# A change to a kernel

A Trainium2 kernel in Tile for eight cores. Each change is traced through the code before it is run; then its result is given, and at the end why.

## The inputs

From the reference program:

~~~python
D_MODEL = 1024
BATCH = 1
SEQ = 1024
DEPTH = 1
CTX_LEN = 256
GRID_W = 64
MIX_WIDTH = D_MODEL
POOL_WIDTH = MIX_WIDTH // 2
POOL_GROUPS = 4
POOL_GROUP_W = POOL_WIDTH // POOL_GROUPS
POOL_WINDOWS = (2, 4, 8, 16)
GLA_WIDTH = MIX_WIDTH - POOL_WIDTH
GLA_HEADS = 4
GLA_DV = GLA_WIDTH // GLA_HEADS
GLA_DK = GLA_DV // 2
GLA_QK = GLA_HEADS * GLA_DK
GATE_RANK = 16
GATE_NORM = 16.0
CHUNK = 32
N_EXPERTS = 16
N_GROUPS = 4
EXPERTS_PER_GROUP = N_EXPERTS // N_GROUPS
TOP_K = 2
D_EXPERT = D_MODEL // 2
MOE_BLOCK = 128
N_MOD = 6
EPS = 1e-6
IN_SPLITS = (POOL_WIDTH, POOL_WIDTH + GLA_QK, POOL_WIDTH + 2 * GLA_QK,
             POOL_WIDTH + 2 * GLA_QK + GLA_WIDTH, POOL_WIDTH + 2 * GLA_QK + 2 * GLA_WIDTH)
IN_WIDTH = IN_SPLITS[-1] + 2 * GATE_RANK
kernel_name = "hybrid_pool_gla_moe_prefix_dit"
_drawn_inputs = setup_float32
def setup_float32(seed: int = 0) -> dict:
    key = jax.random.key(0)
    ks = jax.random.split(key, 22)
    nrm = lambda kk, shape, scale: scale * jax.random.normal(kk, shape, jnp.float32)
    return {
        "x": nrm(ks[0], (BATCH, SEQ, D_MODEL), 1.0),
        "c": nrm(ks[1], (BATCH, D_MODEL), 1.0),
        "ctx": nrm(ks[2], (BATCH, CTX_LEN, D_MODEL), 1.0),
        "c_ctx": nrm(ks[3], (D_MODEL,), 1.0),
        "w_mod": nrm(ks[4], (DEPTH, D_MODEL, N_MOD * D_MODEL), 0.5 * D_MODEL ** -0.5),
        "b_mod": nrm(ks[5], (DEPTH, N_MOD * D_MODEL), 0.02),
        "norm1": 1.0 + nrm(ks[6], (DEPTH, D_MODEL), 0.05),
        "norm2": 1.0 + nrm(ks[7], (DEPTH, D_MODEL), 0.05),
        "w_in": nrm(ks[8], (DEPTH, D_MODEL, IN_WIDTH), D_MODEL ** -0.5),
        "w_gk2": nrm(ks[9], (DEPTH, 2, GATE_RANK, GLA_QK), GATE_RANK ** -0.5),
        "b_gk": nrm(ks[10], (DEPTH, 2, GLA_QK), 0.5),
        "w_pool": nrm(ks[11], (DEPTH, POOL_GROUPS, POOL_GROUP_W, POOL_GROUP_W), POOL_GROUP_W ** -0.5),
        "pool_scale": 1.0 + nrm(ks[12], (DEPTH, POOL_WIDTH), 0.1),
        "gla_gain": 1.0 + nrm(ks[13], (DEPTH, GLA_DV), 0.05),
        "w_out": nrm(ks[14], (DEPTH, MIX_WIDTH, D_MODEL), MIX_WIDTH ** -0.5),
        "w_router": nrm(ks[15], (D_MODEL, N_EXPERTS), D_MODEL ** -0.5),
        "router_bias": nrm(ks[16], (N_EXPERTS,), 0.01),
        "w1": nrm(ks[17], (DEPTH, N_EXPERTS, D_MODEL, D_EXPERT), D_MODEL ** -0.5),
        "w3": nrm(ks[18], (DEPTH, N_EXPERTS, D_MODEL, D_EXPERT), D_MODEL ** -0.5),
        "w2": nrm(ks[19], (DEPTH, N_EXPERTS, D_EXPERT, D_MODEL), D_EXPERT ** -0.5),
        "norm_f": 1.0 + nrm(ks[20], (D_MODEL,), 0.05),
    }
def setup_float32(seed=0):
    import zlib
    import numpy as np
    out = dict(_drawn_inputs(seed))
    spreads = {}
    factors = {'ctx': 4.025, 'c_ctx': 4.714, 'gla_gain': 3.256}
    for name, (base, spread) in spreads.items():
        noise = np.random.default_rng([zlib.crc32(name.encode()), seed]).standard_normal(out[name].shape)
        drawn = base * np.exp(spread * noise) if base else spread * noise
        out[name] = __import__('jax').numpy.asarray(drawn.astype(out[name].dtype))
    for name, factor in factors.items():
        out[name] = (out[name] * factor).astype(out[name].dtype)
    return out
def setup_inputs():
    return {k: jnp.asarray(v).astype(jnp.bfloat16) for k, v in setup_float32(0).items()}
~~~

## The kernel

This version passes the check below. Parts that the changes do not touch are left out, as marked.

~~~python
import numpy as np
import ml_dtypes
from concourse import mybir, bass
from concourse.libnrt import PhysicalAddress, get_dma_mask_from_physical, logical_to_physical_core_id
ALL = ("core_a", "core_b", "hbm")
GRP = [list(range(8))]
BF = mybir.dt.bfloat16
F32 = mybir.dt.float32
OP = mybir.AluOpType
AF = mybir.ActivationFunctionType
AX = mybir.AxisListType
CAP = 40
GROUPS = ((0, 16), (16, 16), (32, 8))
NJ = len(GROUPS)
WINDOWS = (2, 4, 8, 16)
BIG = 1e30
def input_shard_spec():
    return {
        "x": (None, ALL, None),
        "ctx": (None, ALL, None),
# ... lines 21 to 33 left out
def _tables():
# ... lines 35 to 37 left out
    ident = np.eye(128)
    kt = np.zeros((128, 2, 4, 128))
    qt = np.zeros((128, 2, 128))
    for d in range(2):
        cum = (s <= i) if d == 0 else (s >= i)
        for c in range(4):
# ... lines 44 to 46 left out
            kt[:, d, c, :] = kk * valid[None, :]
            cols = slice(32 * c, 32 * c + 32)
            qt[:, d, cols] = cum[:, cols].astype(float) - ref[:, None]
# ... lines 50 to 52 left out
    early = np.concatenate([ident, np.ones((128, 128))], 1)
    late = np.concatenate([
        kst.reshape(128, -1), kt.reshape(128, -1), qt.reshape(128, -1), mask.reshape(128, -1), iota], 1)
# ... lines 56 to 58 left out
    for g, w in enumerate(WINDOWS):
# ... lines 60 to 67 left out
    return early.astype(bf), late.astype(bf), rows.reshape(8, 128, -1).astype(bf), cols.reshape(128, -1).astype(bf)
def kernel(tc, ins, outs):
    nc = tc.nc
    V, A, T, G, S = nc.vector, nc.scalar, nc.tensor, nc.gpsimd, nc.sync
# ... lines 72 to 77 left out
    def bc(ap, shape):
        return ap.to_broadcast(shape)
    def after(load, inst):
        tc.add_manual_dep(load.ins, inst.ins.name,
                          mybir.DependencyInfo(mybir.DependencyClass.Sync, mybir.DependencyReason.DATA),
# ... lines 83 to 91 stand in the diff
        m2g = rx.tile([128, 8, 32], F32, name="m2g")
        kvr = rx.tile([128, 8, 2, 2, 33], BF, name="kvr")
        snr = rx.tile([128, 8, 2, 32], BF, name="snr")
        ug = rx.tile([128, 8, 512], BF, name="ug")
        xrecv = [rx.tile([128, 8, 4 * NS], BF, name=f"xrecv{i}") for i in range(2)]
# ... lines 97 to 118 stand in the diff
        sload(vp[56:64, :], ins["norm2"][0, :].rearrange("(a p) -> a p", p=128), G)
        sload(vp[64:68, :], ins["pool_scale"][0, :].rearrange("(a p) -> a p", p=128), G)
        winQK = sb.tile([128, 8, 512], BF, tag="W0", name="winQK")
        def load_win(lo, hi, tag, nm):
            t = winQK[:, :, lo - 512:hi - 512] if tag == "W0" else sb.tile([128, 8, hi - lo], BF, tag=tag, name="win" + nm)
            return t, sload(t[:], ins["w_in"][0, :, lo:hi].rearrange("(k p) f -> p k f", p=128))
        winR, _ = load_win(2048, 2080, "WR", "R")
        w2g = sb.tile([33, 512], BF, name="w2g")
        V.memset(w2g[:], 0.0)
        sload(w2g[0:16, 0:256], ins["w_gk2"][0, 0, :, :], G)
        sload(w2g[16:32, 256:512], ins["w_gk2"][0, 1, :, :], G)
        sload(w2g[32:33, :], ins["b_gk"][:, :, :].rearrange("o n k -> o (n k)"), G)
        winK, _ = load_win(768, 1024, "W0", "K")
        late = sb.tile([128, late_np.shape[1]], BF, name="late")
        KST = late[:, 0:256].rearrange("p (d f) -> p d f", d=2)
        KT = late[:, 256:1280].rearrange("p (d f) -> p d f", d=2)
        QT = late[:, 1280:1536].rearrange("p (d f) -> p d f", d=2)
        MASK = late[:, 1536:1792].rearrange("p (d f) -> p d f", d=2)
# ... lines 137 to 140 left out
        onesf = sb.tile([128, 128], F32, name="onesf")
        V.memset(onesf[:], 1.0)
# ... lines 143 to 149 left out
        rowt = sb.tile([128, 64], BF, name="rowt")
        colt = sb.tile([128, 5, 128], BF, name="colt")
        gainb = sb.tile([128, 128], BF, name="gainb")
# ... lines 153 to 159 stand in the diff
        sload(late[:, 0:256], late_d[:, 0:256])
        pid = S.partition_id()
        sload(rowt[:], rows_d[bass.ds(pid, 1), :, :].rearrange("o p f -> (o p) f"))
        sload(colt[:], cols_d[:, :].rearrange("p (g f) -> p g f", g=5))
        winU, _ = load_win(0, 512, "W2", "U")
        winQ, _ = load_win(512, 768, "W0", "Q")
        sload(late[:, 256:], late_d[:, 256:])
        sload(gainb[:], ins["gla_gain"][0:1, :].to_broadcast([128, 128]))
        sload(rbias[:], ins["router_bias"][:].rearrange("(o e) -> o e", o=1).to_broadcast([128, 16]))
        winG, gates["kv"] = load_win(1536, 2048, "W3", "G")
        sload(wpool[:], ins["w_pool"][0, :, :, :].rearrange("g c d -> c g d"))
# ... lines 171 to 177 stand in the diff
                                        *[y[:] for ys in yrt for y in ys]]) as cc:
            free = list(cc.sems)
            def gather(dst, src_, pat, mode):
                r = free.pop(0)
                inc = cc.remote_dma_broadcast_einops(dst, src_, remote_sem=r, **{mode: pat})
# ... lines 183 to 188 stand in the diff
            V.tensor_scalar(csb[:], cs[:], 0.5, None, OP.mult)
            pc = bank([128, 2], F32)
            T.matmul(pc[:], csb[:], ident[0:2, 0:2], start=True, stop=True)
            cT = sb.tile([128, 2], BF, name="cT")
            V.tensor_copy(cT[:], pc[:])
            pm1 = bank([128, 16, 2])
            for c in range(16):
                T.matmul(pm1[:, c, :], wm1[:, c * 128:(c + 1) * 128], cT[:], start=True, stop=True)
# ... lines 197 to 209 stand in the diff
                r = sb.tile([128, width], F32, name=nm)
                G.tensor_tensor(r[:], m[:], mhalf[:, 0:width], OP.pow)
                return r
            junk = wk.tile([128, 1024], BF, tag="junk", name="junk")
            ss = sb.tile([128, 2], F32, name="ss")
            V.memset(ss[:], 1.0)
            A.activation(junk[:], xt[:], AF.Square, accum_out=ss[:, 0:1])
            junk2 = wk.tile([32, 1024], BF, tag="junk2", name="junk2")
            V.scalar_tensor_tensor(junk2[:], ct[:], 1.0, ct[:], OP.mult, OP.mult, accum_out=ss[0:32, 1:2])
            rs1 = rstd_of(ss[:], 1024.0, 2, "rs1")
            xn = sb.tile([128, 1024], BF, tag="xn", name="xn")
# ... lines 221 to 237 stand in the diff
            mB = sb.tile([128, 8, 2], F32, name="mB")
            b1 = bc(bm[:, 0:16].rearrange("p (a o) -> p a o", o=1), [128, 16, 2])
            n1p = wk.tile([128, 8, 2], F32, name="n1p")
            V.scalar_tensor_tensor(n1p[:], b1[:, 8:16, :], 1.0, bc(n1T.rearrange("p (a o) -> p a o", o=1), [128, 8, 2]), OP.add, OP.mult)
            V.tensor_tensor(mA[:], m1r[:, 8:16, :], bc(n1T.rearrange("p (a o) -> p a o", o=1), [128, 8, 2]), OP.mult)
            V.tensor_tensor(mA[:], mA[:], n1p[:], OP.add)
            V.tensor_tensor(mB[:], m1r[:, 0:8, :], b1[:, 0:8, :], OP.add)
# ... lines 245 to 263 stand in the diff
            T.matmul(plc[:], rT[:, 128:160], w2g[:], start=True, stop=True)
            spx = sb.tile([128, 512], BF, name="spx")
# ... lines 266 to 272 stand in the diff
                T.matmul(pkx[:], hTk[k][:, 0:128], winK[:, k, :], start=(k == 0), stop=(k == 7))
            for k in range(8):
                T.matmul(pkc[:], hTk[k][:, 128:160], winK[:, k, :], start=(k == 0), stop=(k == 7))
            kvs = sb.tile([128, 8, 2, 2, 33], BF, name="kvs")
            kvw = kvs[:].rearrange("p (a q) x d c -> p x d a q c", a=2)
            ptot = bank([128, 2, 4])
            for x_, (sp, n) in enumerate(((spx, 128), (spc, 32))):
                for c4 in range(4):
                    T.matmul(ptot[:, x_, c4:c4 + 1], sp[:, c4 * 128:(c4 + 1) * 128], ones[0:n, 0:1], start=True, stop=True)
            khs = []
            for x_, (n, sp, pk_) in enumerate(((128, spx, pkx), (32, spc, pkc))):
# ... lines 284 to 286 left out
                ek = wk.tile([n, 2, 256], BF, tag=("ea0", "ek1")[x_], name=f"ek{x_}")
                A.activation(ek[:], pe[:], AF.Exp, scale=-1.0 / 16.0)
                kh = wk.tile([n, 2, 256], BF, tag=("ea1", "kh1")[x_], name=f"kh{x_}")
                V.tensor_tensor(kh[:], ek[:], bc(pk_[:].rearrange("p (o f) -> p o f", o=1), [n, 2, 256]), OP.mult)
                khs.append(kh)
            for x_ in range(2):
                A.activation(kvw[:, x_, :, :, :, 32],
                             bc(ptot[:, x_, :].rearrange("p (d a o) -> p d a o", d=2, o=1), [128, 2, 2, 4]), AF.Exp, scale=-1.0 / 16.0)
            pvx = bank([128, 512])
            pvc = bank([32, 512])
            for k in range(8):
                T.matmul(pvx[:], hTk[k][:, 0:128], winV[:, k, :], start=(k == 0), stop=(k == 7))
            for k in range(8):
                T.matmul(pvc[:], hTk[k][:, 128:160], winV[:, k, :], start=(k == 0), stop=(k == 7))
            vx = sb.tile([128, 512], BF, name="vx")
            vc = sb.tile([32, 512], BF, name="vc")
            V.tensor_copy(vx[:], pvx[:])
            A.copy(vc[:], pvc[:])
            for x_, vv in enumerate((vx, vc)):
                pk = bank([128, 4, 128])
                for c4 in range(4):
                    d, pair = c4 // 2, c4 % 2
# ... lines 309 to 321 stand in the diff
            for m in range(4):
                wq = (winQ, winK)[m // 2]
                for k in range(8):
                    T.matmul(pqk[:, m, :], wq[:, k, (m % 2) * 128:(m % 2) * 128 + 128], hTk[k][:, 0:128], start=(k == 0), stop=(k == 7))
            qT = sb.tile([128, 2, 128], BF, name="qT")
# ... lines 327 to 332 stand in the diff
            sns = sb.tile([128, 8, 2, 32], BF, name="sns")
            sf = sb.tile([128, 2, 8, 32], F32, name="sf")
            order = [list(range(8)), list(range(7, -1, -1))]
            prev = [kvr[:, order[d][0], 1, d, 0:32] for d in range(2)]
            for i in range(1, 8):
                for d in range(2):
                    n = order[d][i]
                    o = sst_[d][i % 2][:] if i < 7 else sf[:, d, order[d][0], :]
                    V.scalar_tensor_tensor(o, prev[d], af[:, n, 2 + d:3 + d], kvr[:, n, 1, d, 0:32], OP.mult, OP.add)
                    prev[d] = o
            for i in range(7):
                for d in range(2):
                    n = order[d][i]
                    o = sf[:, d, order[d][i + 1], :]
                    V.scalar_tensor_tensor(o, prev[d], af[:, n, d:d + 1], kvr[:, n, 0, d, 0:32], OP.mult, OP.add)
                    prev[d] = o
# ... lines 349 to 364 stand in the diff
            w13s = []
            wtag = ("W0", "W1", "W2", "W3")
            thg = wk.tile([128, 512], F32, tag="f2k", name="thg")
            A.activation(thg[:], pg[:], AF.Tanh, scale=0.5)
            sg = wk.tile([128, 512], F32, tag="f2k2", name="sg")
            V.scalar_tensor_tensor(sg[:], thg[:], 1.0, pg[:], OP.add, OP.mult)
            gate = sb.tile([128, 4, 128], BF, name="gate")
            V.scalar_tensor_tensor(gate[:], sg[:].rearrange("p (h f) -> p h f", h=4), 0.5,
                                   bc(gainb[:].rearrange("p (o f) -> p o f", o=1), [128, 4, 128]), OP.mult, OP.mult)
            pm2 = bank([128, 32])
            for c in range(32):
                T.matmul(pm2[:, c:c + 1], wm2[:, c * 128:(c + 1) * 128], cT[:, 0:1], start=True, stop=True)
# ... lines 377 to 426 stand in the diff
                for pair in range(2):
                    h = 2 * pair + par
                    V.scalar_tensor_tensor(gl[:, h, :], po[par][:, pair, :], rso[:, h:h + 1], gate[:, h, :], OP.mult, OP.mult)
            mixP = sb.tile([128, 4, 128], BF, name="mixP")
            mixG = sb.tile([128, 4, 128], BF, name="mixG")
            pp = bank([128, 4, 128])
            for g in range(4):
                for j in range(8):
                    T.matmul(pp[:, g, :], rowm[:, (g * 8 + j) * 2:(g * 8 + j) * 2 + 2, :].rearrange("p a b -> p (a b)"),
                             ug[:, j, g * 128:(g + 1) * 128], start=(j == 0), stop=(j == 7))
            pr1 = sb.tile([128, 4, 128], BF, name="pr1")
            A.copy(pr1[:], pp[:])
            pp2 = bank([128, 4, 128])
            for g in range(4):
                T.matmul(pp2[:, g, :], u[:, g * 128:(g + 1) * 128], negi[:], start=True, stop=False)
                T.matmul(pp2[:, g, :], pr1[:, g, :], colt[:, g, :], start=False, stop=True)
# ... lines 443 to 447 left out
            for g in range(4):
                A.activation(mixP[:, g, :], pm[:, g, :], AF.Copy, scale=psT[:, g:g + 1])
            pgl = bank([128, 4, 128], BF)
# ... lines 451 to 457 stand in the diff
                    t = sb.tile([128, 8, 512], BF, tag=wtag[2 * e + i], name=f"{nm}s{e}")
                    ld = sload(t[:], ins[nm][0, e, :, :].rearrange("(k p) f -> p k f", p=128))
                    if e == 1:
                        gates.setdefault("x", ld)
                    w13s.append(t)
                t = sb.tile([128, 4, 1024], BF, tag=("wm2", "rowm")[e], name=f"w2s{e}")
                sload(t[:], ins["w2"][0, e, :, :].rearrange("(k p) f -> p k f", p=128))
                w2s.append(t)
            sload(normfb[:], ins["norm_f"][:].rearrange("(o e) -> o e", o=1).to_broadcast([128, 1024]))
            m2v = sb.tile([128, 32], F32, name="m2v")
            V.tensor_reduce(m2v[:], m2g[:].rearrange("p r f -> p f r"), AX.X, OP.add)
            V.tensor_tensor(m2v[:], m2v[:], bm[:, 16:48], OP.add)
            gx1, sx2, gx2 = m2v[:, 0:8], m2v[:, 8:16], m2v[:, 24:32]
            A2 = sb.tile([128, 8], F32, name="A2")
            V.scalar_tensor_tensor(A2[:], m2v[:, 16:24], 1.0, n2T, OP.add, OP.mult)
# ... lines 473 to 475 left out
            V.tensor_tensor(wr2[:], wrf[:], bc(A2[:].rearrange("p (k o) -> p k o", o=1), [128, 8, 16]), OP.mult)
# ... lines 477 to 482 left out
            T.matmul(plbb[:], onesf[0:1, :], lbr[:], start=True, stop=True)
            lb = sb.tile([128, 16], F32, name="lb")
# ... lines 485 to 503 stand in the diff
            for hf in range(2):
                for kk in range(4):
                    dch = hf * 4 + kk
                    V.scalar_tensor_tensor(x2T[hf][:, kk, :], py[hf][:, kk, :], gx1[:, dch:dch + 1], xT[:, dch, :], OP.mult, OP.add)
                A.activation(sq[hf][:], x2T[hf][:], AF.Square)
                A.copy(x2b[hf][:], x2T[hf][:])
# ... lines 510 to 515 left out
            rs2 = rstd_of(pss[:], 1024.0, 1, "rs2")
            x2n = [sb.tile([128, 512], BF, name=f"x2n{i}") for i in range(2)]
            pxt = [bank([128, 512], BF, name=f"pxt{i}") for i in range(2)]
            for k in range(8):
                T.transpose(pxt[k // 4][:, (k % 4) * 128:(k % 4 + 1) * 128], x2b[k // 4][:, k % 4, :], ident)
            for hf in range(2):
                A.activation(x2n[hf][:], pxt[hf][:], AF.Copy, scale=rs2[:, 0:1])
            z = wk.tile([128, 16], F32, name="z")
            V.scalar_tensor_tensor(z[:], plg[:], rs2[:, 0:1], lb[:], OP.mult, OP.add)
            s0 = wk.tile([128, 4, 4], F32, name="s0")
            A.activation(s0[:].rearrange("p a b -> p (a b)"), z[:], AF.Tanh, scale=0.5)
            sbz = sb.tile([128, 4, 4], F32, name="sbz")
            V.scalar_tensor_tensor(sbz[:], s0[:], 0.5, rb5[:], OP.mult, OP.add)
            prs = wk.tile([128, 4, 6], F32, name="prs")
            V.tensor_tensor(prs[:, :, 0:3], sbz[:, :, 0:3], sbz[:, :, 1:4], OP.add)
            V.tensor_tensor(prs[:, :, 3:5], sbz[:, :, 0:2], sbz[:, :, 2:4], OP.add)
            V.tensor_tensor(prs[:, :, 5:6], sbz[:, :, 0:1], sbz[:, :, 3:4], OP.add)
            gsc = wk.tile([128, 4], F32, name="gsc")
            V.tensor_reduce(gsc[:], prs[:], AX.X, OP.max)
            gmax = wk.tile([128, 1], F32, name="gmax")
            V.tensor_reduce(gmax[:], gsc[:], AX.X, OP.max)
            gew = wk.tile([128, 4], F32, name="gew")
            V.scalar_tensor_tensor(gew[:], gsc[:], gmax[:, 0:1], w4[:], OP.is_ge, OP.mult)
            wmax = wk.tile([128, 1], F32, name="wmax")
            V.tensor_reduce(wmax[:], gew[:], AX.X, OP.max)
            gm = wk.tile([128, 4, 1], F32, name="gm")
            V.tensor_scalar(gm[:, :, 0], gew[:], wmax[:, 0:1], -BIG, OP.not_equal, OP.mult)
            gs = wk.tile([128, 4, 1], F32, name="gs")
            V.tensor_scalar(gs[:, :, 0], gew[:], wmax[:, 0:1], None, OP.is_equal)
            v16 = wk.tile([128, 4, 4], F32, name="v16")
            V.tensor_tensor(v16[:], sbz[:], bc(gm[:], [128, 4, 4]), OP.add)
            m8 = wk.tile([128, 8], F32, name="m8")
            V.max(m8[:], v16[:].rearrange("p a b -> p (a b)"))
            V.tensor_copy(rp[:, 0:2], m8[:, 0:2])
            vr = wk.tile([128, 4, 4], F32, name="vr")
            V.match_replace(vr[:].rearrange("p a b -> p (a b)"), rp[:], v16[:].rearrange("p a b -> p (a b)"), BIG)
# ... lines 552 to 557 stand in the diff
            V.scalar_tensor_tensor(posm[:], ppos[:], 1.0, self_, OP.add, OP.mult)
            P = [sb.tile([128, 8, CAP], BF, tag=f"kt{b}", name=f"P{b}") for b in range(2)]
# ... lines 560 to 565 stand in the diff
                    k = hf * 4 + kk
                    for b in range(2):
                        pd = bank([128, 4, NS])
                        T.matmul(pd[:].rearrange("p a b -> p (a b)"), x2n[hf][:, kk * 128:(kk + 1) * 128],
                                 P[b][:].rearrange("p e f -> p (e f)"), start=True, stop=True)
                        dst = xsend[hf][:, b * 4:b * 4 + 4, kk * NS:(kk + 1) * NS]
                        if b == 0:
                            V.tensor_scalar(dst, pd[:], A2[:, k:k + 1], sx2[:, k:k + 1], OP.mult, OP.add)
                        else:
                            xi = A.activation(dst, pd[:], AF.Identity, bias=sx2[:, k:k + 1], scale=A2[:, k:k + 1])
# ... lines 576 to 581 stand in the diff
            V.tensor_tensor(wsel[:], s1_[:], self_, OP.mult)
            wsum = wk.tile([128, 1], F32, name="wsum")
            V.tensor_reduce(wsum[:], wsel[:], AX.X, OP.add)
            wrec = wk.tile([128, 1], F32, name="wrec")
            V.reciprocal(wrec[:], wsum[:])
            wn = sb.tile([128, 16], BF, name="wn")
            V.tensor_scalar(wn[:], wsel[:], wrec[:, 0:1], None, OP.mult)
            PT = []
            for e in range(2):
                for j, (c0, n) in enumerate(GROUPS):
                    pw = sb.tile([128, 8, n], BF, name=f"Pw{e}{j}")
                    for b in range(2):
                        V.tensor_tensor(pw[:, b * 4:b * 4 + 4, :], P[b][:].rearrange("p (r e) c -> p e r c", e=2)[:, e, :, c0:c0 + n],
                                        bc(wn[:].rearrange("p (r e a) -> p e r a", e=2, a=1)[:, e, b * 4:b * 4 + 4, :], [128, 4, n]), OP.mult)
                    ppt = bank([8 * n, 128], BF)
                    T.transpose(ppt[:], pw[:].rearrange("p r a -> p (r a)"), ident)
# ... lines 598 to 603 stand in the diff
                for hc in range(4):
                    p1 = bank([128, 8, CAP])
# ... lines 606 to 610 left out
                    s1 = wk.tile([128, 8, CAP], BF, name=f"s1{hc % 2}")
                    A.activation(s1[:], p1[:], AF.Silu)
                    for j, (c0, n) in enumerate(GROUPS):
                        V.tensor_tensor(hTt[j][:, hc], s1[:, :, c0:c0 + n], p3[:, :, c0:c0 + n], OP.mult)
                for j, (c0, n) in enumerate(GROUPS):
                    ysend = sb.tile([8 * n, 1024], BF, tag=f"ys{j}", name=f"ysend{e}{j}")
                    for hf in range(2):
                        pyy = bank([8 * n, 512])
                        for hc in range(4):
# ... lines 620 to 649 stand in the diff
                def phys(q):
                    return logical_to_physical_core_id(base + q, arm.node_id_4)
                me = int(arm) % 128
# ... lines 653 to 664 stand in the diff
~~~

## The check

Each version is built for the chip and then run in the instruction-level simulator with its race detector on. The run must end, and the outputs must be finite and agree with the reference within bounds. A version can fail by a data race, a semaphore race, a deadlock, NaN or inf, wrong values, a read of memory that it has not written, or a refusal by the build. The simulator fills memory that was never written with NaN and refuses most reads of bytes that still belong to an earlier tile. Tile gives a tile its slot at its first write; tiles of one tag take their slots in the order in which the code first writes them, while other ready work may be reordered; a deadlock over slots is found when the kernel is built.

## Change 1, to the kernel above

~~~diff
--- before.py
+++ after.py
@@ -83,9 +83,13 @@
                           reason="load issue order")
     NS = 2 * CAP
     with tc.sbuf_pool(name="rx", bufs=1) as rx, tc.sbuf_pool(name="sb", bufs=1) as sb, \
-            tc.sbuf_pool(name="wk", bufs=1) as wk, tc.psum_pool(name="ps", bufs=8) as ps:
+            tc.sbuf_pool(name="wk", bufs=1) as wk, tc.psum_pool(name="ps", bufs=8) as ps, tc.manual_schedule():
         def bank(shape, dt=F32, name="bank"):
             return ps.tile(shape, dt, tag="b", name=name)
+        def warmup(n):
+            w = bank([128, 256], name="wb")
+            for _ in range(n):
+                T.matmul(w[:], ident, early[:], start=True, stop=True)
         def sload(dst, src, eng=None):
             return (eng or S).dma_start(out=dst, in_=src)
         m1g = rx.tile([128, 8, 32], F32, name="m1g")
@@ -97,22 +101,22 @@
         yrt = [[rx.tile([8 * n, 1024], BF, name=f"yrecv{i}{c0}") for c0, n in GROUPS] for i in range(2)]
         warm = sb.tile([1, 2], F32, name="warm")
         V.memset(warm[:], 0.0)
-        def preload(func):
-            A.activation(warm[:, 1:2], warm[:, 0:1], func)
+        def preload(func, src=None):
+            A.activation(warm[:, 1:2], warm[:, 0:1] if src is None else src, func)
         preload(AF.Tanh)
         cp = sb.tile([2, 128], BF, name="cp")
         sload(cp[0:1, :], ins["c"][:, :])
         sload(cp[1:2, :], ins["c_ctx"][:].rearrange("(o p) -> o p", o=1), A)
+        xt = sb.tile([128, 1024], BF, name="xt")
+        sload(xt[:], ins["x"][0, :, :])
         wm1 = sb.tile([128, 2048], BF, tag="wm1", name="wm1")
         sload(wm1[:], ins["w_mod"][0, :, 0:2048])
+        ct = sb.tile([32, 1024], BF, name="ct")
+        sload(ct[:], ins["ctx"][0, :, :], A)
         early = sb.tile([128, 256], BF, name="early")
         sload(early[:], early_d[:, :], A)
         ident = early[:, 0:128]
         ones = early[:, 128:256]
-        xt = sb.tile([128, 1024], BF, name="xt")
-        sload(xt[:], ins["x"][0, :, :])
-        ct = sb.tile([32, 1024], BF, name="ct")
-        sload(ct[:], ins["ctx"][0, :, :], A)
         vp = sb.tile([68, 128], BF, name="vp")
         sload(vp[0:48, :], ins["b_mod"][0, :].rearrange("(a p) -> a p", p=128), G)
         sload(vp[48:56, :], ins["norm1"][0, :].rearrange("(a p) -> a p", p=128), G)
@@ -153,7 +157,7 @@
         wpool = sb.tile([128, 4, 128], BF, name="wpool")
         wr = sb.tile([128, 8, 16], BF, name="wr")
         rbias = sb.tile([128, 16], BF, name="rbias")
-        wout = sb.tile([128, 8, 1024], BF, tag="wout", name="wout")
+        wouth = [sb.tile([128, 8, 512], BF, tag=f"og{i}", name=f"wout{i}") for i in range(2)]
         normfb = sb.tile([128, 1024], BF, name="normfb")
         winV, ld = load_win(1024, 1536, "W1", "V")
         gates["m1"] = ld
@@ -171,7 +175,7 @@
         sload(wm2[:], ins["w_mod"][0, :, 2048:6144])
         sload(wr[:], ins["w_router"][:, :].rearrange("(k p) f -> p k f", p=128))
         for q in range(4):
-            ld = sload(wout[:, :, q * 256:(q + 1) * 256], ins["w_out"][0, :, q * 256:(q + 1) * 256].rearrange("(k p) f -> p k f", p=128))
+            ld = sload(wouth[q // 2][:, :, (q % 2) * 256:(q % 2 + 1) * 256], ins["w_out"][0, :, q * 256:(q + 1) * 256].rearrange("(k p) f -> p k f", p=128))
             gates.setdefault("m2", ld)
         with tc.collective(replica_groups=GRP, sems=7 + 2 * NJ,
                            shared_outs=[m1g[:], m2g[:], kvr[:], snr[:], ug[:], xrecv[0][:], xrecv[1][:],
@@ -183,6 +187,7 @@
                 cc.wait_inc(r, inc, acquire=[dst])
             th0 = wk.tile([2, 128], F32, name="th0")
             A.activation(th0[:], cp[:], AF.Tanh, scale=0.5)
+            preload(AF.Softplus, th0[0:1, 0:1])
             cs = wk.tile([2, 128], F32, name="cs")
             V.scalar_tensor_tensor(cs[:], th0[:], 1.0, cp[:], OP.add, OP.mult)
             csb = wk.tile([2, 128], BF, name="csb")
@@ -197,13 +202,7 @@
             m1 = sb.tile([128, 32], F32, name="m1")
             m1i = V.tensor_copy(m1[:], pm1[:].rearrange("p a b -> p (a b)"))
             after(gates["m1"], m1i)
-            preload(AF.Softplus)
             gather(m1g[:], m1[:], "R p f -> S p R f", "repeat")
-            pv = bank([128, 68], F32)
-            T.matmul(pv[:], vp[:], ident[0:68, 0:68], start=True, stop=True)
-            vT = sb.tile([128, 68], F32, name="vT")
-            V.tensor_copy(vT[:], pv[:])
-            bm, n1T, n2T, psT = vT[:, 0:48], vT[:, 48:56], vT[:, 56:64], vT[:, 64:68]
             def rstd_of(ss, n, width, nm):
                 m = wk.tile([128, width], F32, name=nm + "_m")
                 V.tensor_scalar(m[:], ss, 1.0 / n, 1e-6, OP.mult, OP.add)
@@ -221,17 +220,21 @@
             V.tensor_scalar(xn[:], xt[:], rs1[:, 0:1], None, OP.mult)
             cn = sb.tile([32, 1024], BF, tag="cn", name="cn")
             V.tensor_scalar(cn[:], ct[:], rs1[0:32, 1:2], None, OP.mult)
-            px = bank([128, 8, 128], BF)
-            for k in range(8):
-                T.transpose(px[:, k, :], xn[:, k * 128:(k + 1) * 128], ident)
-            pcx = bank([128, 8, 32], BF)
-            for k in range(8):
-                T.transpose(pcx[:, k, :], cn[:, k * 128:(k + 1) * 128], ident[0:32, 0:32])
+            warmup(10)
+            px = [bank([128, 4, 160], BF, name=f"px{i}") for i in range(2)]
+            for k in range(8):
+                T.transpose(px[k % 2][:, k // 2, 0:128], xn[:, k * 128:(k + 1) * 128], ident)
+            for k in range(8):
+                T.transpose(px[k % 2][:, k // 2, 128:160], cn[:, k * 128:(k + 1) * 128], ident[0:32, 0:32])
+            pv = bank([128, 68], F32)
+            T.matmul(pv[:], vp[:], ident[0:68, 0:68], start=True, stop=True)
+            vT = sb.tile([128, 68], F32, name="vT")
+            V.tensor_copy(vT[:], pv[:])
+            bm, n1T, n2T, psT = vT[:, 0:48], vT[:, 48:56], vT[:, 56:64], vT[:, 64:68]
             pxr = bank([128, 8, 128], BF)
             for k in range(8):
                 T.transpose(pxr[:, k, :], xt[:, k * 128:(k + 1) * 128], ident)
-            xT = sb.tile([128, 8, 128], BF, name="xT")
-            V.tensor_copy(xT[:], pxr[:])
+            warmup(16)
             m1r = wk.tile([128, 16, 2], F32, name="m1r")
             V.tensor_reduce(m1r[:].rearrange("p a b -> p (a b)"), m1g[:].rearrange("p r f -> p f r"), AX.X, OP.add)
             mA = sb.tile([128, 8, 2], F32, name="mA")
@@ -245,19 +248,21 @@
             hTk = []
             for k in range(8):
                 h = sb.tile([128, 160], BF, name=f"hT{k}")
-                if k % 2 == 0:
-                    V.tensor_scalar(h[:, 0:128], px[:, k, :], mA[:, k, 0:1], mB[:, k, 0:1], OP.mult, OP.add)
-                    V.tensor_scalar(h[:, 128:160], pcx[:, k, :], mA[:, k, 1:2], mB[:, k, 1:2], OP.mult, OP.add)
-                else:
-                    A.activation(h[:, 0:128], px[:, k, :], AF.Identity, bias=mB[:, k, 0:1], scale=mA[:, k, 0:1])
-                    A.activation(h[:, 128:160], pcx[:, k, :], AF.Identity, bias=mB[:, k, 1:2], scale=mA[:, k, 1:2])
+                pk_ = px[k % 2][:, k // 2, :]
+                for v, sl in enumerate((slice(0, 128), slice(128, 160))):
+                    if k % 2 == 0:
+                        V.tensor_scalar(h[:, sl], pk_[:, sl], mA[:, k, v:v + 1], mB[:, k, v:v + 1], OP.mult, OP.add)
+                    else:
+                        A.activation(h[:, sl], pk_[:, sl], AF.Identity, bias=mB[:, k, v:v + 1], scale=mA[:, k, v:v + 1])
                 hTk.append(h)
             pr = bank([32, 160])
             for k in range(8):
                 T.matmul(pr[:], winR[:, k, :], hTk[k][:], start=(k == 0), stop=(k == 7))
             rT = sb.tile([33, 160], BF, name="rT")
             V.memset(rT[32:33, :], 1.0)
+            xT = sb.tile([128, 8, 128], BF, name="xT")
             V.tensor_copy(rT[0:32, :], pr[:])
+            V.tensor_copy(xT[:], pxr[:])
             plx = bank([128, 512])
             T.matmul(plx[:], rT[:, 0:128], w2g[:], start=True, stop=True)
             plc = bank([32, 512])
@@ -266,7 +271,13 @@
             spc = sb.tile([32, 512], BF, name="spc")
             A.activation(spx[:], plx[:], AF.Softplus, scale=-1.0)
             A.activation(spc[:], plc[:], AF.Softplus, scale=-1.0)
-            preload(AF.Exp)
+            preload(AF.Exp, spc[0:1, 0:1])
+            rowm = sb.tile([128, 64, 64], BF, tag="rowm", name="rowm")
+            def row_matrices(g):
+                G.tensor_tensor(rowm[:, g * 16:g * 16 + 16, :], bc(colt[:, 4:5, 0:64], [128, 16, 64]),
+                                bc(rowt[:, g * 16:g * 16 + 16].rearrange("p (a o) -> p a o", o=1), [128, 16, 64]), OP.mult)
+            for g in range(2):
+                row_matrices(g)
             pkc = bank([32, 256])
             pkx = bank([128, 256])
             for k in range(8):
@@ -309,13 +320,12 @@
                     for par in range(2):
                         h = pair * 2 + par
                         T.matmul(pk[64 * par:64 * par + 64, c4, :], khs[x_][:, d, h * 64:h * 64 + 64], vv[:, h * 128:(h + 1) * 128], start=True, stop=True)
-                for d in range(2):
-                    dst = kvw[:, x_, d, :, :, 0:32]
-                    sr = pk[:, 2 * d:2 * d + 2, :].rearrange("p a (q c) -> p a q c", q=4)
-                    if d == 0:
-                        V.tensor_copy(dst, sr)
-                    else:
-                        kvi = A.copy(dst, sr)
+                dst = kvs[:, :, x_, :, 0:32].rearrange("p s d c -> p d s c")
+                sr = pk[:].rearrange("p (d a) (q c) -> p d (a q) c", d=2, c=32)
+                if x_ == 0:
+                    V.tensor_copy(dst, sr)
+                else:
+                    kvi = A.copy(dst, sr)
             after(gates["kv"], kvi)
             gather(kvr[:].rearrange("p r x d c -> p r (x d c)"), kvs[:].rearrange("p r x d c -> p r (x d c)"), "R p S f -> S p R f", "rearrange")
             pqk = bank([128, 4, 128])
@@ -327,6 +337,33 @@
             kT = sb.tile([128, 2, 128], BF, name="kT")
             A.activation(qT[:], pqk[:, 0:2, :], AF.Copy, scale=0.125)
             V.tensor_copy(kT[:], pqk[:, 2:4, :])
+            negi = sb.tile([128, 128], BF, name="negi")
+            V.tensor_scalar(negi[:], ident, -1.0, None, OP.mult)
+            pu = bank([128, 512])
+            for k in range(8):
+                T.matmul(pu[:], hTk[k][:, 0:128], winU[:, k, :], start=(k == 0), stop=(k == 7))
+            u = sb.tile([128, 512], BF, name="u")
+            A.copy(u[:], pu[:])
+            row_matrices(2)
+            row_matrices(3)
+            kts, qts = [], []
+            for c4 in range(4):
+                d, pair = c4 // 2, c4 % 2
+                pa = bank([128, 512])
+                pb = bank([128, 256])
+                T.matmul(pa[:], spx[:, c4 * 128:(c4 + 1) * 128], KT[:, d, :], start=True, stop=True)
+                T.matmul(pb[:, 0:128], spx[:, c4 * 128:(c4 + 1) * 128], QT[:, d, :], start=True, stop=True)
+                T.matmul(pb[:, 128:256], spx[:, c4 * 128:(c4 + 1) * 128], MASK[:, d, :], start=True, stop=True)
+                ea = wk.tile([128, 4, 128], BF, name=f"ea{c4 % 2}")
+                eb = wk.tile([128, 2, 128], BF, name=f"eb{c4 % 2}")
+                A.activation(ea[:], pa[:].rearrange("p (c f) -> p c f", c=4), AF.Exp, scale=-1.0 / 16.0)
+                A.activation(eb[:], pb[:].rearrange("p (c f) -> p c f", c=2), AF.Exp, scale=-1.0 / 16.0)
+                kt = sb.tile([128, 4, 128], BF, name=f"kt{c4}")
+                qt = sb.tile([128, 2, 128], BF, name=f"qt{c4}")
+                V.tensor_tensor(kt[:], ea[:], bc(kT[:, pair:pair + 1, :], [128, 4, 128]), OP.mult)
+                V.tensor_tensor(qt[:], eb[:], bc(qT[:, pair:pair + 1, :], [128, 2, 128]), OP.mult)
+                kts.append(kt)
+                qts.append(qt)
             af = sb.tile([128, 8, 4], F32, name="af")
             V.tensor_copy(af[:], kvr[:].rearrange("p r x d c -> p r (x d) c")[:, :, :, 32])
             sst_ = [[sb.tile([128, 32], F32, name=f"st{d}{i}") for i in range(2)] for d in range(2)]
@@ -349,16 +386,19 @@
             A.copy(sns[:, :, 0, :], sf[:, 0])
             V.tensor_copy(sns[:, :, 1, :], sf[:, 1])
             gather(snr[:].rearrange("p r d c -> p r (d c)"), sns[:].rearrange("p r d c -> p r (d c)"), "R p S f -> S p R f", "rearrange")
-            rowm = sb.tile([128, 64, 64], BF, tag="rowm", name="rowm")
-            G.tensor_tensor(rowm[:], bc(colt[:, 4:5, 0:64], [128, 64, 64]), bc(rowt[:].rearrange("p (a o) -> p a o", o=1), [128, 64, 64]), OP.mult)
-            negi = sb.tile([128, 128], BF, name="negi")
-            V.tensor_scalar(negi[:], ident, -1.0, None, OP.mult)
-            pu = bank([128, 512])
-            for k in range(8):
-                T.matmul(pu[:], hTk[k][:, 0:128], winU[:, k, :], start=(k == 0), stop=(k == 7))
-            u = sb.tile([128, 512], BF, name="u")
-            A.copy(u[:], pu[:])
             gather(ug[:], u[:], "R p f -> S p R f", "repeat")
+            sTs = {}
+            for d in range(2):
+                for par in range(2):
+                    pp = bank([128, 2, 128])
+                    for pair in range(2):
+                        c4 = d * 2 + pair
+                        for c in range(4):
+                            T.matmul(pp[:, pair, c * 32:c * 32 + 32], kts[c4][64 * par:64 * par + 64, c, :],
+                                     qts[c4][64 * par:64 * par + 64, 0, c * 32:c * 32 + 32], start=True, stop=True)
+                    sT = sb.tile([128, 2, 128], BF, name=f"sT{d}{par}")
+                    V.tensor_tensor(sT[:], pp[:], bc(MASK[:, d:d + 1, :], [128, 2, 128]), OP.mult)
+                    sTs[d, par] = sT
             pg = bank([128, 512])
             for k in range(8):
                 T.matmul(pg[:], hTk[k][:, 0:128], winG[:, k, :], start=(k == 0), stop=(k == 7))
@@ -377,50 +417,28 @@
             m2 = sb.tile([128, 32], F32, name="m2")
             after(gates["m2"], V.tensor_copy(m2[:], pm2[:]))
             gather(m2g[:], m2[:], "R p f -> S p R f", "repeat")
-            kts, qts = [], []
-            for c4 in range(4):
-                d, pair = c4 // 2, c4 % 2
-                pa = bank([128, 512])
-                pb = bank([128, 256])
-                T.matmul(pa[:], spx[:, c4 * 128:(c4 + 1) * 128], KT[:, d, :], start=True, stop=True)
-                T.matmul(pb[:, 0:128], spx[:, c4 * 128:(c4 + 1) * 128], QT[:, d, :], start=True, stop=True)
-                T.matmul(pb[:, 128:256], spx[:, c4 * 128:(c4 + 1) * 128], MASK[:, d, :], start=True, stop=True)
-                ea = wk.tile([128, 4, 128], BF, name=f"ea{c4 % 2}")
-                eb = wk.tile([128, 2, 128], BF, name=f"eb{c4 % 2}")
-                A.activation(ea[:], pa[:].rearrange("p (c f) -> p c f", c=4), AF.Exp, scale=-1.0 / 16.0)
-                A.activation(eb[:], pb[:].rearrange("p (c f) -> p c f", c=2), AF.Exp, scale=-1.0 / 16.0)
-                kt = sb.tile([128, 4, 128], BF, name=f"kt{c4}")
-                qt = sb.tile([128, 2, 128], BF, name=f"qt{c4}")
-                V.tensor_tensor(kt[:], ea[:], bc(kT[:, pair:pair + 1, :], [128, 4, 128]), OP.mult)
-                V.tensor_tensor(qt[:], eb[:], bc(qT[:, pair:pair + 1, :], [128, 2, 128]), OP.mult)
-                kts.append(kt)
-                qts.append(qt)
-            sTs = {}
-            for d in range(2):
-                for par in range(2):
-                    pp = bank([128, 2, 128])
-                    for pair in range(2):
-                        c4 = d * 2 + pair
-                        for c in range(4):
-                            T.matmul(pp[:, pair, c * 32:c * 32 + 32], kts[c4][64 * par:64 * par + 64, c, :],
-                                     qts[c4][64 * par:64 * par + 64, 0, c * 32:c * 32 + 32], start=True, stop=True)
-                    sT = sb.tile([128, 2, 128], BF, name=f"sT{d}{par}")
-                    V.tensor_tensor(sT[:], pp[:], bc(MASK[:, d:d + 1, :], [128, 2, 128]), OP.mult)
-                    sTs[d, par] = sT
+            warmup(8)
             po = [bank([128, 2, 128], name="po0"), bank([128, 2, 128], name="po1")]
             for par in range(2):
                 for pair in range(2):
                     h = pair * 2 + par
                     for d in range(2):
-                        T.matmul(po[par][:, pair, :], sTs[d, par][:, pair, :], vx[:, h * 128:(h + 1) * 128], start=(d == 0), stop=False)
+                        T.matmul(po[par][:, pair, :], sTs[d, par][:, pair, :], vx[:, h * 128:(h + 1) * 128],
+                                 start=(d == 0 and pair == 0), stop=False, skip_group_check=True)
+            for par in range(2):
+                for pair in range(2):
                     for d in range(2):
                         T.matmul(po[par][:, pair, :], qts[d * 2 + pair][64 * par:64 * par + 64, 1, :],
-                                 snr[64 * par:64 * par + 64, pair * 4:pair * 4 + 4, d, :], start=False, stop=(d == 1))
+                                 snr[64 * par:64 * par + 64, pair * 4:pair * 4 + 4, d, :], start=False, stop=(d == 1), skip_group_check=True)
             sso = sb.tile([128, 4], F32, name="sso")
             for par in range(2):
                 for pair in range(2):
-                    jk = wk.tile([128, 128], BF, name=f"jk{pair}")
-                    A.activation(jk[:], po[par][:, pair, :], AF.Square, accum_out=sso[:, 2 * pair + par:2 * pair + par + 1])
+                    jk = wk.tile([128, 128], BF, name=f"jk{par}{pair}")
+                    acc = sso[:, 2 * pair + par:2 * pair + par + 1]
+                    if par == 0:
+                        A.activation(jk[:], po[par][:, pair, :], AF.Square, accum_out=acc)
+                    else:
+                        V.scalar_tensor_tensor(jk[:], po[par][:, pair, :], 1.0, po[par][:, pair, :], OP.mult, OP.mult, accum_out=acc)
             rso = rstd_of(sso[:], 128.0, 4, "rso")
             gl = sb.tile([128, 4, 128], BF, name="gl")
             for par in range(2):
@@ -451,7 +469,7 @@
             for h in range(4):
                 T.transpose(pgl[:, h, :], gl[:, h, :], ident)
             V.tensor_copy(mixG[:], pgl[:])
-            preload(AF.Silu)
+            preload(AF.Silu, gl[0:1, 0, 0:1])
             w2s = []
             for e in range(2):
                 for i, nm in enumerate(("w1", "w3")):
@@ -485,19 +503,13 @@
             V.tensor_copy(lb[:], plbb[:])
             rb5 = sb.tile([128, 4, 4], F32, name="rb5")
             V.tensor_scalar(rb5[:].rearrange("p a b -> p (a b)"), rbias[:], 0.5, None, OP.add)
-            gx2b = sb.tile([128, 1024], F32, name="gx2b")
-            for hf in range(2):
-                pgb = bank([128, 512])
-                for k in range(4):
-                    gd = wk.tile([128, 128], F32, name=f"gd{k % 2}")
-                    V.tensor_scalar(gd[:], ident, gx2[:, hf * 4 + k:hf * 4 + k + 1], None, OP.mult)
-                    T.matmul(pgb[:, k * 128:(k + 1) * 128], onesf[:], gd[:], start=True, stop=True)
-                A.copy(gx2b[:, hf * 512:(hf + 1) * 512], pgb[:])
             py = [bank([128, 4, 128], name="py0"), bank([128, 4, 128], name="py1")]
-            for dch in range(8):
-                for c in range(8):
-                    mx = (mixP, mixG)[c // 4]
-                    T.matmul(py[dch // 4][:, dch % 4, :], wout[:, c, dch * 128:(dch + 1) * 128], mx[:, c % 4, :], start=(c == 0), stop=(c == 7))
+            for half in range(2):
+                mx = (mixP, mixG)[half]
+                for dch in range(8):
+                    for c in range(4):
+                        T.matmul(py[dch // 4][:, dch % 4, :], wouth[dch // 4][:, half * 4 + c, (dch % 4) * 128:(dch % 4 + 1) * 128], mx[:, c, :],
+                                 start=(half == 0 and c == 0 and dch % 4 == 0), stop=(half == 1 and c == 3), skip_group_check=True)
             x2T = [wk.tile([128, 4, 128], F32, tag=("f2k", "f2k2")[i], name=f"x2T{i}") for i in range(2)]
             sq = [sb.tile([128, 4, 128], BF, tag="xn", name="sq0"), sb.tile([128, 4, 128], BF, tag="cn", name="sq1")]
             x2b = [sb.tile([128, 4, 128], BF, name=f"x2b{i}") for i in range(2)]
@@ -552,6 +564,7 @@
             sel = sb.tile([128, 4, 4], BF, name="sel")
             V.scalar_tensor_tensor(sel[:], vr[:], 0.5 * BIG, bc(gs[:], [128, 4, 4]), OP.is_gt, OP.mult)
             self_ = sel[:].rearrange("p a b -> p (a b)")
+            warmup(24)
             ppos = bank([128, 16])
             T.matmul(ppos[:], TRI, self_, start=True, stop=True)
             posm = sb.tile([128, 16], BF, name="posm")
@@ -560,6 +573,7 @@
             for b in range(2):
                 V.tensor_tensor(P[b][:], bc(IOTA.rearrange("p (o f) -> p o f", o=1), [128, 8, CAP]),
                                 bc(posm[:, b * 8:b * 8 + 8].rearrange("p (e o) -> p e o", o=1), [128, 8, CAP]), OP.is_equal)
+            warmup(8)
             xsend = [sb.tile([128, 8, 4 * NS], BF, tag=f"xs{i}", name=f"xsend{i}") for i in range(2)]
             for hf in range(2):
                 for kk in range(4):
@@ -576,6 +590,14 @@
                 if hf == 1:
                     after(gates["x"], xi)
                 gather(xrecv[hf][:], xsend[hf][:], "R p S f -> S p R f", "rearrange")
+            gx2b = sb.tile([128, 1024], F32, name="gx2b")
+            for hf in range(2):
+                pgb = bank([128, 512])
+                for k in range(4):
+                    gd = wk.tile([128, 128], F32, name=f"gd{k % 2}")
+                    V.tensor_scalar(gd[:], ident, gx2[:, hf * 4 + k:hf * 4 + k + 1], None, OP.mult)
+                    T.matmul(pgb[:, k * 128:(k + 1) * 128], onesf[:], gd[:], start=True, stop=True)
+                A.copy(gx2b[:, hf * 512:(hf + 1) * 512], pgb[:])
             s1_ = wk.tile([128, 16], F32, name="s1_")
             V.tensor_scalar(s1_[:], s0[:].rearrange("p a b -> p (a b)"), 0.5, 0.5, OP.mult, OP.add)
             wsel = sb.tile([128, 16], F32, name="wsel")
@@ -598,6 +620,10 @@
                     t = sb.tile([8 * n, 128], BF, name=f"PT{e}{j}")
                     A.copy(t[:], ppt[:])
                     PT.append(t)
+            warmup(16)
+            og = [sb.tile([128, 8, 512], BF, tag=f"og{i}", name=f"og{i}") for i in range(2)]
+            for i in range(2):
+                V.memset(og[i][:], 0.0)
             for e in range(2):
                 xe = [xrecv[hf][:].rearrange("p r (k e c) -> p k e r c", k=4, e=2) for hf in range(2)]
                 hTt = [sb.tile([128, 4, 8, n], BF, name=f"hTt{e}{c0}") for c0, n in GROUPS]
@@ -620,30 +646,28 @@
                             T.matmul(pyy[:], hTt[j][:, hc].rearrange("p r a -> p (r a)"), w2s[e][:, hc, hf * 512:(hf + 1) * 512], start=(hc == 0), stop=(hc == 3))
                         V.tensor_tensor(ysend[:, hf * 512:(hf + 1) * 512], pyy[:], gx2b[0:8 * n, hf * 512:(hf + 1) * 512], OP.mult)
                     gather(yrt[e][j][:], ysend[:], "R (S a) f -> S (R a) f", "rearrange")
-        og = sb.tile([128, 8, 1024], BF, tag="wout", name="og")
-        V.memset(og[:], 0.0)
-        p3s = [bank([128, 512], name="p3a"), bank([128, 512], name="p3b")]
-        ssf = sb.tile([128, 2], F32, name="ssf")
-        pn = [wk.tile([128, 512], F32, tag="f2k", name="pn0"), wk.tile([128, 512], F32, tag="f2k2", name="pn1")]
-        for hf in range(2):
-            for k in range(4):
-                T.matmul(p3s[hf][:, k * 128:(k + 1) * 128], x2b[hf][:, k, :], ident, start=(k == 0), stop=False, skip_group_check=True)
-        for e in range(2):
+        with tc.collective(replica_groups=GRP, shared_outs=[og[0][:], og[1][:]], sems=2, stream="fin") as cc:
+            p3s = [bank([128, 512], name="p3a"), bank([128, 512], name="p3b")]
+            ssf = sb.tile([128, 2], F32, name="ssf")
+            pn = [wk.tile([128, 512], F32, tag="f2k", name="pn0"), wk.tile([128, 512], F32, tag="f2k2", name="pn1")]
             for hf in range(2):
+                for k in range(4):
+                    T.matmul(p3s[hf][:, k * 128:(k + 1) * 128], x2b[hf][:, k, :], ident, start=(k == 0), stop=False, skip_group_check=True)
+            for e in range(2):
                 for j in range(NJ):
-                    T.matmul(p3s[hf][:], PT[e * NJ + j][:], yrt[e][j][:, hf * 512:(hf + 1) * 512], start=False, stop=(e == 1 and j == NJ - 1), skip_group_check=True)
-        for hf in range(2):
-            jf = wk.tile([128, 512], BF, tag=("junk", "junk2")[hf], name=f"jf{hf}")
-            A.activation(jf[:], p3s[hf][:], AF.Square, accum_out=ssf[:, hf:hf + 1])
-            V.tensor_tensor(pn[hf][:], p3s[hf][:], normfb[:, hf * 512:(hf + 1) * 512], OP.mult)
-        sst = sb.tile([128, 1], F32, name="sst")
-        V.tensor_tensor(sst[:], ssf[:, 0:1], ssf[:, 1:2], OP.add)
-        rsf = rstd_of(sst[:], 1024.0, 1, "rsf")
-        ot = sb.tile([128, 1024], BF, name="ot")
-        V.tensor_scalar(ot[:, 0:512], pn[0][:], rsf[:, 0:1], None, OP.mult)
-        A.activation(ot[:, 512:1024], pn[1][:], AF.Copy, scale=rsf[:, 0:1])
-        with tc.collective(replica_groups=GRP, shared_outs=[og[:]], sems=1, stream="fin") as cc:
-            (r,) = cc.sems
+                    for hf in range(2):
+                        T.matmul(p3s[hf][:], PT[e * NJ + j][:], yrt[e][j][:, hf * 512:(hf + 1) * 512], start=False, stop=(e == 1 and j == NJ - 1), skip_group_check=True)
+            for hf in range(2):
+                jf = wk.tile([128, 512], BF, tag=("junk", "junk2")[hf], name=f"jf{hf}")
+                A.activation(jf[:], p3s[hf][:], AF.Square, accum_out=ssf[:, hf:hf + 1])
+            sst = sb.tile([128, 1], F32, name="sst")
+            V.tensor_tensor(sst[:], ssf[:, 0:1], ssf[:, 1:2], OP.add)
+            rsf = rstd_of(sst[:], 1024.0, 1, "rsf")
+            for hf in range(2):
+                V.tensor_tensor(pn[hf][:], p3s[hf][:], normfb[:, hf * 512:(hf + 1) * 512], OP.mult)
+            ot = [sb.tile([128, 512], BF, name=f"ot{i}") for i in range(2)]
+            V.tensor_scalar(ot[0][:], pn[0][:], rsf[:, 0:1], None, OP.mult)
+            A.activation(ot[1][:], pn[1][:], AF.Copy, scale=rsf[:, 0:1])
             for arm in tc.SwitchCoreId([mybir.EngineType.Pool]):
                 rank = arm.logical % 8
                 base = arm.logical - rank
@@ -653,12 +677,15 @@
                 if rank == 0:
                     cc.wait_entry_barrier(synchronizes=[])
                     n = sum(bin(get_dma_mask_from_physical(phys(q), me)).count("1") for q in range(1, 8))
-                    cc.wait_inc(r, n, acquire=[og[:]], expected_ns=1500)
+                    for i in range(2):
+                        cc.wait_inc(cc.sems[i], n, acquire=[og[i][:]], expected_ns=1500)
                 else:
                     pa = PhysicalAddress.from_phys(phys(0), node_id=arm.node_id_4)
-                    cc.remote_dma(og[:, rank, :], ot[:], remote_sem=r, pid=pa.pnc, routing_id=pa.rid,
-                                  dma_engine_mask=get_dma_mask_from_physical(me, phys(0)))
-        S.dma_start(out=out[0, 0:128, :], in_=ot[:])
+                    for i in range(2):
+                        cc.remote_dma(og[i][:, rank, :], ot[i][:], remote_sem=cc.sems[i], pid=pa.pnc, routing_id=pa.rid,
+                                      dma_engine_mask=get_dma_mask_from_physical(me, phys(0)))
         ov = out[0, :, :].rearrange("(r p) f -> p r f", p=128)
-        S.dma_start(out=ov[:, 1:4, :], in_=og[:, 1:4, :])
-        A.dma_start(out=ov[:, 4:8, :], in_=og[:, 4:8, :])
+        for i, eng in enumerate((S, A)):
+            eng.dma_start(out=ov[:, 0, i * 512:(i + 1) * 512], in_=ot[i][:])
+        for i, eng in enumerate((S, A)):
+            eng.dma_start(out=ov[:, 1:8, i * 512:(i + 1) * 512], in_=og[i][:, 1:8, :])
~~~

### Trace

1. Hunks in order.
 - `tc.manual_schedule()` is added, with `warmup(n)` on tag "b" (8 banks).
 - `preload` takes a source. The `xt` and `ct` loads move earlier.
 - `wout` becomes `wouth[0..1]`, tags og0 and og1.
 - `px` becomes two banks `[128, 4, 160]` holding x and ctx columns. `pv`/`vT` and the `xT` copy move later.
 - `rowm` is built in four slices of 16.
 - The kvs copies go one per `x_`.
 - `negi`, `u`, `kts`/`qts` and `sTs` move earlier.
 - `po` gets one start per bank. The sums of squares split between ScalarE and VectorE.
 - `py` runs mixP first, then mixG.
 - `gx2b` moves after the sends.
 - `og` and `ot` become halves. The last collective opens earlier with two semaphores, and the stores split by column half.

2. Bank rotation under written order. The visible banks run: 1 pc, 2 pm1, 3 wb, 4 px0, 5 px1, 6 pv, 7 pxr, 8 wb, 9 pr, 10 plx, 11 plc, 12 pkc, 13 pkx, 14 ptot. Does any bank need the slot of one whose reader comes later? Bank 9 reuses pc, read long before. px0 and px1 are read by the `h` writes before `pr`. pxr is read by `V.tensor_copy(xT[:], pxr[:])` before plx. The lines that allocate `pe` are left out; with one bank per trip, pkx and pkc are read within the next few banks. `pa`/`pb` are consumed inside their own trip. No slot cycle shows.

3. `warmup` operands: `ident` is 128x128 bf16, `early` is 128x256, and the output is 1024 bytes in one bank. The names are assigned before the first call. The banks are written and never read, so the next user waits only for TensorE, which finishes matmuls in program order. Nothing reads the result.

4. `px` layout: four rows of 320 bytes are 1280 bytes, inside 2 KiB. k=0 writes px0 row 0, k=3 px1 row 1, k=7 px1 row 3. Context goes to columns 128 to 160, starting at byte 256 of a row, word aligned and of even length. The Trainium skill says a 2-byte transpose overwrites and clears bits, not data, so later transposes keep earlier columns. VectorE reads px0 (even k), ScalarE reads px1 (odd k): different banks.

5. Does anything use `vT` before its new place? `bm` and `n1T` are first read at `b1` and `n1p`, after `V.tensor_copy(vT[:], pv[:])`. `xT` is read only at x2T. The preload sources are `th0` (just written), `spc` (just written) and `gl` (written before mixP). All three feed `[1, 1]` outputs in `warm`. This closes.

6. `row_matrices(g)` writes rowm rows 16g to 16g+15; g=3 ends at 63. The reader takes rows (g*8+j)*2 and the next, last 62 and 63. `rowt` and `colt` are loaded earlier on S. `w2s` for e=1 takes tag "rowm" after those reads.

7. The kvs copy: dst is (d, s, c) with 2, 8, 32. The source merges a (step 128) and q (step 32, 4 trips) into 8 steps of 32. Old s was a*4+q, so the order agrees. Column 32 stays with the exp. `kvi` is the x_=1 ScalarE copy.

8. `po` starts. par=0: pair 0 d=0 starts and clears the bank's bits, d=1 adds. Pair 1 d=0 has clear bits on columns 128 to 255, so it overwrites, and d=1 adds. The snr terms then add to set bits. Each par has its own bank. `py` is alike: half 0 dch=0 c=0 clears py0, dch=1 c=0 overwrites its clear columns, dch=4 starts py1, and half 1 adds everywhere. The weight row half*4+c matches the old c.

9. The sums of squares: for par 0, `A.activation(..., AF.Square, accum_out=acc)` has one PSUM input. For par 1 the line is `V.scalar_tensor_tensor(jk[:], po[par][:, pair, :], 1.0, po[par][:, pair, :], OP.mult, OP.mult, accum_out=acc)`. Are its operands legal? Both tensor inputs are `po[1]`, from `ps.tile`, so both are PSUM. The Trainium skill's PSUM page says a VectorE instruction may take at most one PSUM tensor input; given two, the second reads as zeros with no error. The other VectorE lines with a PSUM operand visible here pair it with SBUF: `sg` pairs `thg` with `pg`, and `kh` pairs `ek` with `pk_`.

10. Followed with numbers: with par=1, pair=0 the product is po*1.0*0 = 0, so sso column 1 is 0; pair 1 gives column 3 = 0. `rstd_of(sso[:], 128.0, 4, "rso")` forms 0/128 + 1e-6, and the power (mhalf by name an exponent of minus one half; its value is in left-out lines) gives 1000. `gl[:, h, :]` for h=1 and 3 is then po times 1000 times gate, instead of a unit-RMS row. Everything stays finite. mixG, py, x2T and the routing all inherit it, and the final norm cannot undo a change to two of four heads. A build that enforces the operand rule would refuse the same line instead; no printed line shows such a check.

11. og tags: `V.memset(og[i][:], 0.0)` needs `wouth[i]` released. Its readers are the py matmuls, earlier on TensorE and already consumed by x2T. The load gate "m2" makes the first wouth write wait for the `m2` copy, which does not need wouth. No cycle.

12. gx2b needs `gx2` from m2v, earlier, and is first read at ysend, later. gd0 and gd1 alternate, with each matmul before reuse.

13. Final collective: two semaphores, two transfers per sender. Rank 0 waits n on each, with n summed over q = 1 to 7 of mask bits. One semaphore serves one half, so no increment of half 1 meets the wait for half 0. Each wait acquires its half before the stores. The memsets precede the collective's entry. The stores cover row block 0 from `ot` and 1 to 7 from `og`, disjoint halves. The p3s order e, j, hf keeps stop on the last j.

14. Weighing: layouts, starts, banks and semaphores close. The one fault is step 9's second PSUM input, met on every schedule. By the stated rule it gives zero sums and finite wrong heads 1 and 3. A build refusal is the second possibility. A pass would need both readings of `po[1]` to be honoured. The forecast is wrong values.

Verdict before the run: it gives wrong values (chance of passing: 36 in 100).

### Result

The version was refused by the build.

~~~text
AssertionError: scalar_tensor_tensor: in0 and in1 cannot both be in PSUM; an instruction reads at most one non-scalar input from PSUM (copy one to SBUF first)
~~~

## Trying a fix

Step 9 found it: `scalar_tensor_tensor` on the par 1 branch passes `po[par][:, pair, :]` as both `in0` and `in1`, and `po` comes from `ps`. The repair must supply an SBUF copy while VectorE keeps its half; no other printed line pairs two PSUM inputs.

~~~diff
--- before.py
+++ after.py
@@ -439,5 +439,7 @@
                         A.activation(jk[:], po[par][:, pair, :], AF.Square, accum_out=acc)
                     else:
-                        V.scalar_tensor_tensor(jk[:], po[par][:, pair, :], 1.0, po[par][:, pair, :], OP.mult, OP.mult, accum_out=acc)
+                        pos = wk.tile([128, 128], F32, tag=f"gd{pair}", name=f"pos{pair}")
+                        V.tensor_copy(pos[:], po[par][:, pair, :])
+                        V.scalar_tensor_tensor(jk[:], pos[:], 1.0, pos[:], OP.mult, OP.mult, accum_out=acc)
             rso = rstd_of(sso[:], 128.0, 4, "rso")
             gl = sb.tile([128, 4, 128], BF, name="gl")
~~~

Both tensor inputs now lie in SBUF, and the float32 copy keeps the sums of squares exact to the same inputs. The copies take tags gd0 and gd1, whose `gd` tiles have the same size and are written only after these reads, so no space is added and no slot cycle arises. The refusal stopped the build early, so a hidden fault in the manual order, bank rotation or final collective remains the main risk; a pass is likelier. Chance of passing: 77 in 100.

The patched version was refused by the build.

~~~text
ValueError: Not enough space for pool "wk" with 18.5 kb per partition, max_allocated=0 in MemoryType.SB. There was 18.15625 kb per partition left
Pool allocated at kernel.py:86
~~~

### A second try, on top of the first

The first fault is gone: the operand refusal no longer appears, and a space fault it hid now shows. Pool `wk` wants 18.5 kb per partition and 18.15625 kb is left, so 0.34375 kb, or 352 bytes, is missing. The first patch likely adds nothing, since its copies share tags gd0 and gd1 at 512 bytes each. Change 1 renamed the square scratch from `jk{pair}` to `jk{par}{pair}`, making four tiles from two; each holds 128 bf16 values, 256 bytes, so `wk` grew by 512 bytes. The repair must supply at least 352 bytes. Nothing reads `jk`, only `accum_out`, so par 1 can take the slots of par 0. That returns 512 bytes and keeps the split between the two engines.

~~~diff
--- before.py
+++ after.py
@@ -434,5 +434,5 @@
             for par in range(2):
                 for pair in range(2):
-                    jk = wk.tile([128, 128], BF, name=f"jk{par}{pair}")
+                    jk = wk.tile([128, 128], BF, name=f"jk{pair}")
                     acc = sso[:, 2 * pair + par:2 * pair + par + 1]
                     if par == 0:
~~~

With two scratch tiles instead of four, `wk` needs 18.0 kb against 18.15625 kb, leaving 160 bytes. VectorE's par 1 write of a slot waits for ScalarE's par 0 square, which depends on nothing later, so no cycle arises. PSUM keeps eight banks in written order. The risk is another hidden fault in the manual order or the final collective, since no run has reached the simulator. Chance of passing: 82 in 100.

The patched version passed the check.

The run confirms that the two patches together pass; the space patch was not run alone, and the patched version was not run on a chip. They cure both faults: VectorE squares an SBUF copy and `wk` fits. The split between the engines stays, at the price of one added VectorE copy per `pair` and of the separate scratch for each `par`, so the VectorE square of a `pair` waits for the ScalarE square of the same `pair`.

## Why change 1 failed

Two rules decide the case. An instruction may read at most one non-scalar input from PSUM, and naming the same bytes twice earns no exemption; the build's message and the Trainium skill's page on PSUM both give the limit. Before the change, ScalarE squared all four slices with one tensor input each.

The second rule shows only once the first is met: in a pool each tag holds its own slots of its largest tile, times `bufs`, and the pool's total must fit in what the other pools leave. Scratch that is never read still counts. Before the change, `jk{pair}` gave two tags for the four slices; `jk{par}{pair}` gives four.

On a chip. The build refuses this version, so no program exists and nothing reaches a chip.

The trace in hindsight. Step 9 found the line and the rule. Step 10 went wrong in ranking the outcomes: "no printed line shows such a check" was taken as ground for running on to zero sums, and step 14 put refusal second. The memory of both operands is known while the kernel is built, and the check's own text lists "a refusal by the build" among the failures. The skill page speaks of what the chip does with the form; the step carried that over to the check, where the build comes first.

Step 14's "The one fault is step 9's second PSUM input" is false. The pool `wk` was also too large, which the second refusal showed. The trace weighs PSUM banks and slot cycles but adds up no SBUF space, and step 1 does not list the new scratch names.

Step 2 claims written order but lists `pkc` as bank 12 and `pkx` as bank 13, the order of the `bank` calls. A tile takes its slot at its first write, and the loop over `pkx` is written first, so the two change places. The conclusion that no slot cycle shows is not affected.

To carry over. When a square or product moves from a ScalarE activation to a two-input VectorE instruction, check the pool of each tensor input; two PSUM inputs, even the same slice twice, are refused at build, so forecast refusal ahead of wrong values. Count each new tag (the name, where a tile has no `tag`) as new space in its pool, even for scratch that nothing reads.
